# A change to a kernel

A Trainium2 kernel in Tile. Each change is traced through the code before it is run; then its result is given, and at the end why.

## The inputs

From the reference program:

~~~python
D_MODEL = 2048
BATCH = 1
SEQ = 512
DEPTH = 1
N_MIXERS = 4
D_FF = 4 * D_MODEL
NORM_EPS = 1e-6
FNET_GROUPS = 8
FNET_GC = D_MODEL // FNET_GROUPS
CONV_WIDTH = 31
GRID_W = 64
NA_HEADS = 16
NA_HEAD_DIM = D_MODEL // NA_HEADS
NA_WIN_H = 8
NA_WIN_W = 16
NA_QCOLS = 16
NA_KBAND = 2 * NA_WIN_W
S5_GC = 16
S5_GROUPS = D_MODEL // S5_GC
S5_STATE = 64
kernel_name = "hybrid_fnet_conformer_natten_s5_encoder"
~~~

The reference program's inputs, by name, type and shape:

~~~text
x: float32 [1, 512, 2048]
mix_norm: float32 [1, 2048]
fnet_w: float32 [1, 2048, 2048]
fnet_b: float32 [1, 2048]
conv_w_in: float32 [0, 2048, 4096]
conv_b_in: float32 [0, 4096]
conv_w_dw: float32 [0, 31, 2048]
conv_b_dw: float32 [0, 2048]
conv_ln_g: float32 [0, 2048]
conv_ln_b: float32 [0, 2048]
conv_w_out: float32 [0, 2048, 2048]
conv_b_out: float32 [0, 2048]
na_w_qkv: float32 [0, 2048, 6144]
na_q_gain: float32 [0, 128]
na_k_gain: float32 [0, 128]
na_rpb: float32 [0, 16, 15, 31]
na_w_o: float32 [0, 2048, 2048]
s5_w_in: float32 [0, 2048, 2048]
s5_a_re: float32 [0, 2, 128, 64]
s5_a_im: float32 [0, 2, 128, 64]
s5_log_dt: float32 [0, 2, 128]
s5_b_re: float32 [0, 2, 128, 64, 16]
s5_b_im: float32 [0, 2, 128, 64, 16]
s5_c_re: float32 [0, 2, 128, 16, 64]
s5_c_im: float32 [0, 2, 128, 16, 64]
s5_d: float32 [0, 128, 16]
s5_w_glu: float32 [0, 2048, 4096]
mlp_norm: float32 [1, 2048]
mlp_w1: float32 [1, 2048, 8192]
mlp_w2: float32 [1, 8192, 2048]
~~~

## The kernel

This version passes the check below.

~~~python
from contextlib import ExitStack
import numpy as np
import concourse.bass as bass
import concourse.tile as tile
from concourse import mybir
from concourse._compat import with_exitstack
F32 = mybir.dt.float32
F32R = mybir.dt.float32r
AF = mybir.ActivationFunctionType
ALU = mybir.AluOpType
P = 128
S = 512
D = 2048
DFF = 8192
G = 8
GC = D // G
EPS = 1e-6
NP = 258
NQ = 256
NT = P + 2 + P
NF = D // P
NE = 8
ZR = 40
POOL_ADDS = (0, 1, 2, 4, 6, 8, 10, 12)
AHEAD = 3
ORDERED = (mybir.EngineType.PE, mybir.EngineType.Activation, mybir.EngineType.DVE, mybir.EngineType.Pool)
ORTHO = 1.0 / float(np.sqrt(S * GC))
_A = np.arange(128)
_B = np.r_[128, 255:128:-1]
_GROUPS = np.arange(G)[:, None] * GC
_COLS = (_GROUPS[:, :, None] + np.stack([_A, _B])[None]).ravel()
_HALF = np.arange(128)
_FIRST = np.r_[_HALF, 128, 256 - _HALF[1:]]
_ORDER = np.r_[_FIRST, S - _FIRST[1:], 256]
_C1 = [("cc", P + 1), ("ss", P - 1)]
_C2 = [("tab", 4 * NT), ("zq", 1), ("sx", 1)]
_C3 = [("ex", G * P), ("ones", P)]
def _offsets(parts):
    off, at = {}, 0
    for name, n in parts:
        off[name] = at
        at += n
    return off, at
def _constants():
    c = np.arange(P)
    odd = (c % 2).astype(np.float64)
    cc = np.cos(2 * np.pi * ((c[:, None] * c[None, :]) % GC) / GC)
    cc[0] = 1 - odd
    cc[:, 0] = 1 - odd
    ss = np.sin(2 * np.pi * ((c[:, None] * c[None, :]) % GC) / GC)
    c1 = [cc, odd[:, None], ss[:, 1:]]
    kp = np.r_[_HALF, 128, 0]
    kq = np.r_[128, _HALF[1:]]
    tabs = []
    for t in range(4):
        n = _ORDER.reshape(2, P, 2)[t // 2, :, t % 2, None]
        tabs += [np.cos(2 * np.pi * ((n * kp) % S) / S) * ORTHO, np.sin(2 * np.pi * ((n * kq) % S) / S) * ORTHO]
    zq = np.ones((P, 1))
    zq[0] = 0.0
    sx = np.where((np.arange(P)[:, None] % 16) < G, 1.0, -1.0)
    c2 = [*tabs, zq, sx]
    ex = np.zeros((P, G, P))
    for g in range(G):
        ex[g, g] = odd
        ex[32 + g, g] = odd
    c3 = [ex.reshape(P, G * P), np.ones((P, P))]
    return [np.concatenate(v, 1).astype(np.float32) for v in (c1, c2, c3)]
@with_exitstack
def fnet_mlp_kernel(ctx: ExitStack, tc, xt, xz, g1t, g2t, bt, wl, wx, w1, w2, c1, c2, c3, out):
    nc = tc.nc
    small = ctx.enter_context(tc.tile_pool(name="small", bufs=1))
    wraw = ctx.enter_context(tc.tile_pool(name="wraw", bufs=3))
    wspl = ctx.enter_context(tc.tile_pool(name="wspl", bufs=2))
    tmp = ctx.enter_context(tc.tile_pool(name="tmp", bufs=2))
    ps = ctx.enter_context(tc.tile_pool(name="ps", bufs=8, space=bass.MemoryType.PSUM))
    keep = ctx.enter_context(tc.tile_pool(name="keep", bufs=1))
    def f32(t):
        return t.bitcast(F32)
    def bank():
        return ps.tile([P, 512], F32, name="ps")
    def load_w(src):
        raw = wraw.tile([P, D], F32, name="raw", tag="raw")
        nc.sync.dma_start(out=raw, in_=src)
        return raw
    def w_tiles():
        hi = wspl.tile([P, D], F32R, name="w_hi", tag="w_hi")
        lo = wspl.tile([P, D], F32R, name="w_lo", tag="w_lo")
        return hi, lo
    def split_w(raw, hi=None, lo=None):
        if hi is None:
            hi, lo = w_tiles()
        nc.scalar.copy(out=hi, in_=raw)
        nc.vector.tensor_tensor(out=lo, in0=raw, in1=f32(hi), op=ALU.subtract)
        return hi, lo
    def mm3(out_ps, l_hi, l_lo, r_hi, r_lo, start, stop):
        nc.tensor.matmul(out_ps, l_hi, r_hi, start=start, stop=False)
        nc.tensor.matmul(out_ps, l_hi, r_lo, start=False, stop=False)
        nc.tensor.matmul(out_ps, l_lo, r_hi, start=False, stop=stop)
    def rsqrt(pool, v, shape, tag):
        sq = pool.tile(shape, F32, name=f"sq_{tag}")
        nc.scalar.activation(out=sq, in_=v, func=AF.Sqrt)
        y = pool.tile(shape, F32, name=f"y_{tag}")
        nc.vector.reciprocal(out=y, in_=sq)
        t = pool.tile(shape, F32, name=f"t_{tag}")
        nc.vector.tensor_tensor(out=t, in0=y, in1=y, op=ALU.mult)
        nc.vector.tensor_tensor(out=t, in0=t, in1=v, op=ALU.mult)
        nc.vector.tensor_scalar(out=t, in0=t, scalar1=-0.5, scalar2=1.5, op0=ALU.mult, op1=ALU.add)
        r = pool.tile(shape, F32, name=f"r_{tag}")
        nc.vector.tensor_tensor(out=r, in0=y, in1=t, op=ALU.mult)
        return r
    def in_program_order(first):
        info = mybir.DependencyInfo(mybir.DependencyClass.NoSync, mybir.DependencyReason.DATA)
        ahead = {}
        for ins in nc.cur_bb.bb.instructions[first:]:
            if ins.engine in ORDERED:
                if ins.engine in ahead:
                    tc.add_manual_dep(ins, ahead[ins.engine], info, reason="program order")
                ahead[ins.engine] = ins.name
    start = len(nc.cur_bb.bb.instructions)
    warm = small.tile([P, 1], F32, name="warm")
    nc.vector.memset(warm, 1.0)
    nc.scalar.activation(out=warm, in_=warm, func=AF.Sqrt)
    g1_sb = small.tile([P, NF], F32, name="g1_sb")
    g2_sb = small.tile([P, NF], F32, name="g2_sb")
    b_sb = small.tile([P, NF], F32, name="b_sb")
    ones = small.tile([P, 2], F32, name="ones")
    ones_r = small.tile([P, P], F32R, name="ones_r")
    pq = tc.alloc_tile_pool(name="pq", bufs=1, side="right")
    p_hi = [pq.tile([P, NP], F32R, name=f"p_hi{g}") for g in range(G)]
    p_lo = [pq.tile([P, NP], F32R, name=f"p_lo{g}") for g in range(G)]
    q_hi = [pq.tile([P, NQ], F32R, name=f"q_hi{g}") for g in range(G)]
    q_lo = [pq.tile([P, NQ], F32R, name=f"q_lo{g}") for g in range(G)]
    xs = pq.tile([P, NP], F32R, name="xs")
    wxs = pq.tile([P, D], F32R, name="wxs")
    ph = tc.alloc_tile_pool(name="ph", bufs=1, side="right")
    ph2 = tc.alloc_tile_pool(name="ph2", bufs=2, side="right")
    o1, n1 = _offsets(_C1)
    o2, n2 = _offsets(_C2)
    o3, n3 = _offsets(_C3)
    c1_sb = ph.tile([P, n1], F32, name="c1_sb")
    c2_sb = ph.tile([P, n2], F32, name="c2_sb")
    ex_r = ph.tile([P, G * P], F32R, name="ex_r")
    x1 = [keep.tile([P, S], F32, name=f"x1_{f}") for f in range(NF)]
    xz_sb = ph.tile([P, 2 * S + 2], F32, name="xz_sb")
    z8 = ph.tile([P, S], F32R, name="z8")
    wx_raw = wraw.tile([P, D], F32, name="wx_raw", tag="raw")
    nc.scalar.dma_start(out=c1_sb, in_=c1)
    nc.scalar.dma_start(out=g1_sb, in_=g1t)
    nc.scalar.dma_start(out=xz_sb[0:ZR], in_=xz)
    for f in range(NF):
        nc.sync.dma_start(out=x1[f], in_=xt[f * P:(f + 1) * P, :])
    nc.vector.memset(f32(ex_r), 0.0)
    nc.vector.memset(f32(z8), 0.0)
    nc.vector.memset(ones, 1.0)
    nc.vector.memset(wx_raw, 0.0)
    nc.gpsimd.dma_start(out=ex_r[0:ZR], in_=c3[0:ZR, o3["ex"]:o3["ex"] + G * P])
    for t in [*p_hi, *p_lo, xs]:
        nc.gpsimd.memset(f32(t)[:, 257:NP], 0.0)
    nc.sync.dma_start(out=c2_sb, in_=c2)
    for o in (0, 32, 64):
        nc.sync.dma_start(out=wx_raw[o:o + 2 * G, :], in_=wx)
    ccx = c1_sb[:, o1["cc"]:o1["cc"] + P + 1]
    ssx = c1_sb[:, o1["ss"]:o1["ss"] + P - 1]
    tab = c2_sb[:, o2["tab"]:o2["tab"] + 4 * NT]
    zq = c2_sb[:, o2["zq"]:o2["zq"] + 1]
    sx = c2_sb[:, o2["sx"]:o2["sx"] + 1]
    def chunk(v, t):
        return v.rearrange("p (h k q) -> p h q k", h=2, q=2)[:, t // 2, t % 2]
    H = D // 2
    raw = ph.tile([P, G, 4, 256], F32, name="raw")
    acc = tmp.tile([P, 2, S], F32, name="acc", tag="tmp")
    squared = {}
    def square(f):
        sq = ph2.tile([P, S], F32, name="sq", tag="s", bufs=4)
        nc.scalar.activation(out=sq, in_=x1[f], func=AF.Square)
        squared[f] = sq
        part = int(f not in POOL_ADDS)
        eng = nc.vector if part else nc.gpsimd
        mine = [i for i in range(NF) if (i not in POOL_ADDS) == part]
        if f == mine[1]:
            eng.tensor_tensor(out=acc[:, part], in0=squared[mine[0]], in1=sq, op=ALU.add)
        elif f > mine[1]:
            eng.tensor_tensor(out=acc[:, part], in0=acc[:, part], in1=sq, op=ALU.add)
    def fold_channels(g):
        xa, xb = x1[2 * g], x1[2 * g + 1]
        s = ph2.tile([P, S], F32, name="s", tag="s", bufs=4)
        ee = ph2.tile([P, S], F32, name="ee")
        oo = ph2.tile([P, S], F32, name="oo")
        ga = g1_sb[:, 2 * g:2 * g + 1]
        nc.scalar.mul(out=s, in_=xb, mul=g1_sb[:, 2 * g + 1:2 * g + 2])
        nc.vector.scalar_tensor_tensor(out=oo, in0=xa, scalar=ga, in1=s, op0=ALU.mult, op1=ALU.subtract)
        nc.vector.scalar_tensor_tensor(out=ee, in0=xa, scalar=ga, in1=s, op0=ALU.mult, op1=ALU.add)
        return ee, oo
    def selfpaired():
        z0, z1 = xz_sb[0:ZR, 0:S], xz_sb[0:ZR, S:2 * S]
        zh = ph2.tile([P, S], F32R, name="zh", tag="s", bufs=4)
        nc.scalar.mul(out=z1, in_=z1, mul=xz_sb[0:ZR, 2 * S + 1:2 * S + 2])
        nc.vector.scalar_tensor_tensor(
            out=z0, in0=z0, scalar=xz_sb[0:ZR, 2 * S:2 * S + 1], in1=z1, op0=ALU.mult, op1=ALU.subtract
        )
        nc.scalar.copy(out=zh[32:ZR], in_=z0[32:ZR])
        nc.vector.tensor_tensor(out=z8[32:ZR], in0=z0[32:ZR], in1=f32(zh)[32:ZR], op=ALU.subtract)
        nc.scalar.copy(out=z8[0:G], in_=z0[0:G])
    def channel_dft(g, ee, oo):
        banks = [bank(), bank()]
        for t in range(4):
            o = (t % 2) * 256 + P + 1
            nc.tensor.matmul(banks[t // 2][:, o:o + P - 1], chunk(oo, t), ssx, start=True, stop=True)
        for t in range(4):
            o = (t % 2) * 256
            pb = banks[t // 2]
            nc.tensor.matmul(pb[:, o:o + P + 1], chunk(ee, t), ccx, start=True, stop=False)
            nc.tensor.matmul(pb[:, o:o + P], chunk(z8, t), ex_r[:, g * P:(g + 1) * P], start=False, stop=True)
        return banks
    def keep_raw(g, banks):
        for h, copy in enumerate((nc.vector.tensor_copy, nc.scalar.copy)):
            copy(out=raw[:, g, 2 * h:2 * h + 2], in_=banks[h].rearrange("p (t k) -> p t k", t=2))
    def square_sums():
        vp = bank()[:, :8]
        for t in range(4):
            for part in range(2):
                nc.tensor.matmul(
                    vp[:, 2 * t:2 * t + 2], chunk(acc[:, part], t), ones, start=part == 0, stop=part == 1
                )
        return vp
    def scale_tables(vp, f):
        mv = ph.tile([P, 4], F32, name="mv")
        nc.vector.tensor_scalar(
            out=mv, in0=vp.rearrange("p (t k) -> p t k", k=2)[:, :, 0], scalar1=1.0 / D, scalar2=EPS,
            op0=ALU.mult, op1=ALU.add,
        )
        folded[f] = fold(f)
        r1 = rsqrt(ph, mv, [P, 4], "r1")
        for t in range(4):
            ts = tab[:, t * NT:(t + 1) * NT]
            nc.vector.tensor_scalar(out=ts, in0=ts, scalar1=r1[:, t:t + 1], scalar2=None, op0=ALU.mult)
    def parity_products(lhs, lo, width):
        bk = bank()
        outs = bk[:, 0:width], bk[:, width:2 * width]
        for odd in (1, 0):
            for t in (odd, 3 - odd):
                nc.tensor.matmul(outs[odd], lhs(t), tab[:, t * NT + lo:t * NT + lo + width], start=t < 2, stop=t >= 2)
        return outs
    def cos_columns(even, odd):
        full = ph2.tile([P, NP], F32, name="full", tag="ee")
        nc.vector.tensor_tensor(out=full[:, 0:P], in0=even[:, 0:P], in1=odd[:, 0:P], op=ALU.add)
        nc.vector.tensor_tensor(out=full[:, P + 1:256], in0=even[:, 1:P], in1=odd[:, 1:P], op=ALU.subtract)
        nc.vector.tensor_tensor(
            out=full[:, P:257:P], in0=even[:, P:P + 2], in1=odd[:, P:P + 2], op=ALU.subtract
        )
        return full[:, :257]
    def sin_columns(even, odd):
        full = ph2.tile([P, NP], F32, name="full", tag="oo")
        nc.vector.tensor_tensor(out=full[:, 0:P], in0=odd, in1=even, op=ALU.add)
        nc.vector.tensor_tensor(out=full[:, P:256], in0=odd, in1=even, op=ALU.subtract)
        return full[:, :256]
    def odd_columns(odd_ps):
        odd = ph2.tile([P, P + 2], F32, name="odd", tag="s", bufs=4)[:, :odd_ps.shape[1]]
        nc.scalar.copy(out=odd, in_=odd_ps)
        return odd
    def position_dft(g):
        cp = parity_products(lambda t: raw[:, g, t, 0:P], 0, P + 2)
        sp = parity_products(lambda t: raw[:, g, t, P:], P + 2, P)
        return cp, sp
    def position_columns(cp, sp):
        c_odd, s_odd = odd_columns(cp[1]), odd_columns(sp[1])
        return cos_columns(cp[0], c_odd), sin_columns(sp[0], s_odd)
    def position_split(g, fp, fq):
        nc.scalar.copy(out=p_hi[g][:, :257], in_=fp)
        nc.scalar.mul(out=q_hi[g], in_=fq, mul=zq)
        nc.vector.tensor_tensor(out=p_lo[g][:, :257], in0=fp, in1=f32(p_hi[g])[:, :257], op=ALU.subtract)
        nc.vector.scalar_tensor_tensor(out=q_lo[g], in0=fq, scalar=zq, in1=f32(q_hi[g]), op0=ALU.mult, op1=ALU.subtract)
    def split_wx():
        nc.scalar.copy(out=wxs, in_=wx_raw)
        nc.gpsimd.tensor_tensor(out=wxs[64:128], in0=wx_raw[64:128], in1=f32(wxs)[64:128], op=ALU.subtract)
    def fold(f):
        if f >= NF:
            raw_w = load_w(w1[f - NF])
            return raw_w[:, :H], raw_w[:, H:]
        raw_w = load_w(wl[f])
        fw = tmp.tile([P, H], F32, name="fold", tag="tmp")
        nc.vector.tensor_tensor(out=fw, in0=raw_w[:, :H], in1=raw_w[:, H:], op=ALU.add)
        nc.vector.tensor_tensor(out=raw_w[:, :H], in0=raw_w[:, :H], in1=raw_w[:, H:], op=ALU.subtract)
        return fw, raw_w[:, :H]
    def split_high(f, src):
        hi, lo = w_tiles()
        w = src[0].shape[1]
        for i, part in enumerate(src):
            nc.scalar.copy(out=hi[:, i * w:(i + 1) * w], in_=part)
        return hi, lo
    def split_low(src, hi, lo, i):
        w = src[0].shape[1]
        cs = slice(i * w, (i + 1) * w)
        nc.vector.tensor_tensor(out=lo[:, cs], in0=src[i], in1=f32(hi[:, cs]), op=ALU.subtract)
    channels = {}
    pending = {}
    def emit_dft(g):
        pending[g] = channel_dft(g, *channels.pop(g))
    for g in range(G):
        square(2 * g)
        channels[g] = fold_channels(g)
        square(2 * g + 1)
        if g == 0:
            selfpaired()
        if g >= AHEAD:
            keep_raw(g - AHEAD, pending.pop(g - AHEAD))
        if g == G - 1:
            vp = square_sums()
        emit_dft(g)
    nc.gpsimd.dma_start(out=ones_r, in_=c3[:, o3["ones"]:o3["ones"] + P])
    folded = {}
    scale_tables(vp, 0)
    for g in sorted(pending):
        keep_raw(g, pending.pop(g))
    w_split = {}
    banks_f = (bank(), bank())
    def linear_p(f, gs, mp):
        hi, lo = w_split[f]
        for g in gs:
            cs = slice(g * P, (g + 1) * P)
            mm3(mp[:, :NP], hi[:, cs], lo[:, cs], p_hi[g], p_lo[g], g == 0, False)
    def linear_x(f, mp):
        nc.tensor.matmul(mp[:, :NP], wxs[:, f * P:(f + 1) * P], xs, start=False, stop=True)
    def linear_q(f, gs, mq):
        hi, lo = w_split[f]
        for g in gs:
            cs = slice(H + g * P, H + (g + 1) * P)
            mm3(mq[:, :NQ], hi[:, cs], lo[:, cs], q_hi[g], q_lo[g], g == 0, g == G - 1)
    mp, mq = banks_f
    xcol = ph.tile([P, 4, 16, G], F32, name="xcol")
    src = raw[:, :, :, P].rearrange("p g t -> p t g").unsqueeze(2)
    nc.vector.tensor_copy(out=xcol, in_=src.broadcast_to([P, 4, 16, G]))
    even, odd = parity_products(lambda t: xcol[:, t].rearrange("p a b -> p (a b)"), 0, P + 2)
    pend = {g: position_dft(g) for g in range(2)}
    cols = {}
    for g in range(G + 1):
        if g < G:
            cols[g] = position_columns(*pend.pop(g))
        if g == 0:
            w_split[0] = split_high(0, folded[0])
            for i in range(2):
                split_low(folded[0], *w_split[0], i)
        if g == 0:
            full = cos_columns(even, odd_columns(odd))
            nc.scalar.mul(out=xs[:, :257], in_=full, mul=sx)
            nc.vector.scalar_tensor_tensor(
                out=xs[32:64, :257], in0=full[32:64], scalar=sx[32:64], in1=f32(xs)[32:64, :257], op0=ALU.mult, op1=ALU.subtract
            )
        if g == 2:
            folded[1] = fold(1)
        if g == 4:
            w_split[1] = split_high(1, folded[1])
        if g == 5:
            for i in range(2):
                split_low(folded[1], *w_split[1], i)
        if g == 6:
            split_wx()
        if g:
            position_split(g - 1, *cols.pop(g - 1))
        if g + 2 < G:
            pend[g + 2] = position_dft(g + 2)
        if g:
            linear_p(0, [g - 1], mp)
            linear_q(0, [g - 1], mq)
    linear_x(0, mp)
    nc.sync.dma_start(out=g2_sb, in_=g2t)
    nc.sync.dma_start(out=b_sb, in_=bt)
    ph2.release()
    ph.release()
    hp_pool = ctx.enter_context(tc.tile_pool(name="hs", bufs=1))
    h_hi = [hp_pool.tile([P, S], F32R, name=f"h_hi{f}") for f in range(NF)]
    h_lo = [hp_pool.tile([P, S], F32R, name=f"h_lo{f}") for f in range(NF)]
    sqacc = hp_pool.tile([P, S], F32, name="sqacc")
    def evacuate(f, mp, mq):
        bf = b_sb[:, f:f + 1]
        xx = x1[f]
        both = bass.AP(tensor=mp.tensor, offset=mp.offset, ap=[mp.ap[0], (1, 2), (1, 256)])
        xv = xx.rearrange("p (t k) -> p t k", t=2)
        yield nc.vector.scalar_tensor_tensor(out=xv, in0=both, scalar=bf, in1=xv, op0=ALU.add, op1=ALU.add)
        yield nc.vector.tensor_tensor(out=xx[:, 1:256], in0=xx[:, 1:256], in1=mq[:, 1:256], op=ALU.subtract)
        yield nc.vector.tensor_tensor(out=xx[:, 256:511], in0=xx[:, 256:511], in1=mq[:, 1:256], op=ALU.add)
        yield nc.scalar.mul(out=h_hi[f], in_=xx, mul=g2_sb[:, f:f + 1])
    folded[2] = fold(2)
    for f in range(NF):
        if f:
            mp, mq = bank(), bank()
            linear_p(f, range(G), mp)
            linear_x(f, mp)
            linear_q(f, range(G), mq)
        n = f + 2
        w_split[n] = split_high(n, folded[n])
        ev = evacuate(f, mp, mq)
        next(ev)
        split_low(folded[n], *w_split[n], 0)
        next(ev)
        split_low(folded[n], *w_split[n], 1)
        for _ in ev:
            pass
        if f + 3 < NF + 2:
            folded[f + 3] = fold(f + 3)
    pq.release()
    for f in range(NF):
        nc.vector.scalar_tensor_tensor(
            out=h_lo[f], in0=x1[f], scalar=g2_sb[:, f:f + 1], in1=f32(h_hi[f]), op0=ALU.mult, op1=ALU.subtract
        )
    waiting = [bank(), bank()]
    for j in range(2):
        hi, lo = w_split[NF + j]
        for f in range(NF):
            cs = slice(f * P, (f + 1) * P)
            nc.tensor.matmul(waiting[j], hi[:, cs], h_hi[f], start=f == 0, stop=False)
            nc.tensor.matmul(waiting[j], lo[:, cs], h_hi[f], start=False, stop=False)
    for j in range(2):
        hi = w_split[NF + j][0]
        for f in range(NF):
            nc.tensor.matmul(waiting[j], hi[:, f * P:(f + 1) * P], h_lo[f], start=False, stop=f == NF - 1)
    in_program_order(start)
    ml = ctx.enter_context(tc.tile_pool(name="ml", bufs=1, side="right"))
    def mlp_norm_scale():
        sq = tmp.tile([P, 2, S], F32R, name="sq", tag="tmp")
        sq_hi, sq_lo = sq[:, 0], sq[:, 1]
        nc.scalar.copy(out=sq_hi, in_=sqacc)
        nc.vector.tensor_tensor(out=sq_lo, in0=sqacc, in1=f32(sq_hi), op=ALU.subtract)
        rp = bank()
        nc.tensor.matmul(rp, ones_r, sq_hi, start=True, stop=False)
        nc.tensor.matmul(rp, ones_r, sq_lo, start=False, stop=True)
        v = sqacc
        nc.vector.tensor_scalar(out=v, in0=rp, scalar1=1.0 / D, scalar2=EPS, op0=ALU.mult, op1=ALU.add)
        return rsqrt(ml, v, [P, S], "r2")
    for f in range(NF):
        if f == 0:
            nc.scalar.activation(out=sqacc, in_=x1[f], func=AF.Square)
        else:
            sqf = tmp.tile([P, 2, S], F32, name="sqf", tag="tmp")[:, 0]
            nc.scalar.activation(out=sqf, in_=x1[f], func=AF.Square)
            nc.vector.tensor_tensor(out=sqacc, in0=sqacc, in1=sqf, op=ALU.add)
    def mlp1_matmuls(j):
        hi, lo = split_w(load_w(w1[j]))
        hp = bank()
        for f in range(NF):
            cs = slice(f * P, (f + 1) * P)
            mm3(hp, hi[:, cs], lo[:, cs], h_hi[f], h_lo[f], f == 0, f == NF - 1)
        return hp
    a_hi = [None] * 8
    a_lo = [None] * 8
    def mlp1_activation(jj, hp, r2):
        ra = tmp.tile([P, 2, S], F32, name="ra", tag="tmp")
        rel, act = ra[:, 0], ra[:, 1]
        nc.vector.scalar_tensor_tensor(out=rel, in0=hp, scalar=0.0, in1=r2, op0=ALU.max, op1=ALU.mult)
        nc.vector.tensor_tensor(out=act, in0=rel, in1=rel, op=ALU.mult)
        a_hi[jj] = ml.tile([P, S], F32R, name=f"a_hi{jj}")
        a_lo[jj] = ml.tile([P, S], F32R, name=f"a_lo{jj}")
        nc.scalar.copy(out=a_hi[jj], in_=act)
        nc.vector.tensor_tensor(out=a_lo[jj], in0=act, in1=f32(a_hi[jj]), op=ALU.subtract)
    r2 = None
    for e in range(NE):
        for jj in range(8):
            if e or jj >= len(waiting):
                hp = mlp1_matmuls(e * 8 + jj)
                if r2 is None:
                    waiting.append(hp)
                    r2 = mlp_norm_scale()
                    for i, hp in enumerate(waiting):
                        mlp1_activation(i, hp, r2)
                else:
                    mlp1_activation(jj, hp, r2)
        for dp in range(8):
            hi, lo = split_w(load_w(w2[e * 8 + dp]))
            yp = [bank(), bank()]
            last = e == NE - 1 and dp == 7
            order = [(k, u) for u in range(2) for k in range(8)] if last else [(k, u) for k in range(8) for u in range(2)]
            for k, u in order:
                cs = slice(k * 256 + u * P, k * 256 + (u + 1) * P)
                mm3(yp[u], hi[:, cs], lo[:, cs], a_hi[k], a_lo[k], k == 0, k == 7)
            for u in range(2):
                d = dp * 2 + u
                nc.vector.tensor_tensor(out=x1[d], in0=x1[d], in1=yp[u], op=ALU.add)
                if e == NE - 1:
                    nc.sync.dma_start(out=out[d * P:(d + 1) * P, :], in_=x1[d])
def kernel(**inputs):
    import concourse.bacc as bacc
    from concourse.bass_utils import run_bass_kernel_spmd
    x = np.asarray(inputs["x"])[0]
    wf = np.asarray(inputs["fnet_w"])[0][:, _COLS]
    w1 = np.asarray(inputs["mlp_w1"])[0][_COLS]
    w2 = np.asarray(inputs["mlp_w2"])[0][:, _COLS]
    g1 = np.asarray(inputs["mix_norm"])[0]
    xt = x.T[:, _ORDER]
    wf4 = wf.reshape(G, GC, NF, P)
    c1, c2, c3 = _constants()
    xz = np.zeros((ZR, 2 * S + 2), x.dtype)
    for o in (0, 32):
        xz[o:o + G] = np.concatenate([xt[0::GC], xt[128::GC], g1[0::GC, None], g1[128::GC, None]], 1)
    arrays = {
        "xt": xt[_COLS],
        "xz": xz,
        "g1t": g1[_COLS].reshape(NF, P).T,
        "g2t": np.asarray(inputs["mlp_norm"])[0][_COLS].reshape(NF, P).T,
        "bt": np.asarray(inputs["fnet_b"])[0][_COLS].reshape(NF, P).T,
        "wl": np.stack([wf4[:, _A], wf4[:, _B]]).transpose(3, 2, 0, 1, 4).reshape(NF, P, D),
        "wx": np.concatenate([wf[0::GC], wf[128::GC]]),
        "w1": w1.reshape(NF, P, DFF // P, P).transpose(2, 1, 0, 3).reshape(DFF // P, P, D),
        "w2": w2.reshape(NE, 8, P, 8, 256).transpose(0, 3, 2, 1, 4).reshape(NE * 8, P, D),
        "c1": c1,
        "c2": c2,
        "c3": c3,
    }
    arrays = {f"in_{k}": np.ascontiguousarray(v) for k, v in arrays.items()}
    nc = bacc.Bacc("TRN2", target_bir_lowering=False, num_devices=1)
    args = [
        nc.dram_tensor(k, v.shape, mybir.dt.from_np(v.dtype), kind="ExternalInput").ap()
        for k, v in arrays.items()
    ]
    args.append(nc.dram_tensor("out_0", (D, S), F32, kind="ExternalOutput").ap())
    with tile.TileContext(nc) as tc:
        fnet_mlp_kernel(tc, *args)
    res = run_bass_kernel_spmd(nc, [arrays], core_ids=[0]).results[0]["out_0"]
    full = np.empty((S, D), np.float32)
    full[np.ix_(_ORDER, _COLS)] = res.T
    return full[None]
~~~

## The check

Each version is built for the chip and then run in the instruction-level simulator with its race detector on. The run must end, and the outputs must be finite and agree with the reference within bounds. A version can fail by a data race, a semaphore race, a deadlock, NaN or inf, wrong values, a read of memory that it has not written, or a refusal by the build. The simulator fills memory that was never written with NaN and refuses most reads of bytes that still belong to an earlier tile. Tile gives a tile its slot at its first write; tiles of one tag take their slots in the order in which the code first writes them, while other ready work may be reordered; a deadlock over slots is found when the kernel is built. The race detector takes semaphore waits and drains, with what follows from them, as order. Queue order serves between TensorE's matmuls and transposes, except in the row-tile case below; on another engine it does not order a compute instruction's write after an earlier compute instruction's read, whatever the distance. It also counts as data races, when nothing orders them, two engines on one PSUM bank and 32-partition quadrant, reads included; two matmuls from different row tiles of one tiling mode into one bank and quadrant; and two Pool instructions in which different Q7 cores both read or both write the same 16 partitions, the cores being counted from each operand's start partition. A wait on an engine's compute instruction covers its earlier compute instructions. Most reads of SBUF or PSUM bytes last written under another tensor's name are refused, padding included.

## Change 1, to the kernel above

~~~diff
--- before.py
+++ after.py
@@ -22,7 +22,11 @@
 NE = 8
 ZR = 40
 POOL_ADDS = (0, 1, 2, 4, 6, 8, 10, 12)
-AHEAD = 3
+AHEAD = 2
+WARM = 22
+EARLY = (6,)
+PACE = 2
+RAW_V = (1, 3)
 ORDERED = (mybir.EngineType.PE, mybir.EngineType.Activation, mybir.EngineType.DVE, mybir.EngineType.Pool)
 ORTHO = 1.0 / float(np.sqrt(S * GC))
 _A = np.arange(128)
@@ -120,6 +124,11 @@
     warm = small.tile([P, 1], F32, name="warm")
     nc.vector.memset(warm, 1.0)
     nc.scalar.activation(out=warm, in_=warm, func=AF.Sqrt)
+    idle = small.tile([P, P], F32, name="idle")
+    nc.vector.memset(idle, 0.0)
+    idle_ps = bank()
+    for _ in range(WARM):
+        nc.tensor.matmul(idle_ps[:, :P], idle, idle, start=True, stop=True)
     g1_sb = small.tile([P, NF], F32, name="g1_sb")
     g2_sb = small.tile([P, NF], F32, name="g2_sb")
     b_sb = small.tile([P, NF], F32, name="b_sb")
@@ -144,9 +153,9 @@
     xz_sb = ph.tile([P, 2 * S + 2], F32, name="xz_sb")
     z8 = ph.tile([P, S], F32R, name="z8")
     wx_raw = wraw.tile([P, D], F32, name="wx_raw", tag="raw")
-    nc.scalar.dma_start(out=c1_sb, in_=c1)
     nc.scalar.dma_start(out=g1_sb, in_=g1t)
     nc.scalar.dma_start(out=xz_sb[0:ZR], in_=xz)
+    nc.scalar.dma_start(out=c1_sb, in_=c1)
     for f in range(NF):
         nc.sync.dma_start(out=x1[f], in_=xt[f * P:(f + 1) * P, :])
     nc.vector.memset(f32(ex_r), 0.0)
@@ -171,19 +180,19 @@
     acc = tmp.tile([P, 2, S], F32, name="acc", tag="tmp")
     squared = {}
     def square(f):
-        sq = ph2.tile([P, S], F32, name="sq", tag="s", bufs=4)
-        nc.scalar.activation(out=sq, in_=x1[f], func=AF.Square)
-        squared[f] = sq
+        squared[f] = ph2.tile([P, S], F32, name="sq", tag="sq", bufs=3)
+        nc.scalar.activation(out=squared[f], in_=x1[f], func=AF.Square)
+    def add_square(f):
         part = int(f not in POOL_ADDS)
         eng = nc.vector if part else nc.gpsimd
         mine = [i for i in range(NF) if (i not in POOL_ADDS) == part]
         if f == mine[1]:
-            eng.tensor_tensor(out=acc[:, part], in0=squared[mine[0]], in1=sq, op=ALU.add)
+            eng.tensor_tensor(out=acc[:, part], in0=squared[mine[0]], in1=squared[f], op=ALU.add)
         elif f > mine[1]:
-            eng.tensor_tensor(out=acc[:, part], in0=acc[:, part], in1=sq, op=ALU.add)
+            eng.tensor_tensor(out=acc[:, part], in0=acc[:, part], in1=squared[f], op=ALU.add)
     def fold_channels(g):
         xa, xb = x1[2 * g], x1[2 * g + 1]
-        s = ph2.tile([P, S], F32, name="s", tag="s", bufs=4)
+        s = ph2.tile([P, S], F32, name="s", tag="s")
         ee = ph2.tile([P, S], F32, name="ee")
         oo = ph2.tile([P, S], F32, name="oo")
         ga = g1_sb[:, 2 * g:2 * g + 1]
@@ -193,14 +202,12 @@
         return ee, oo
     def selfpaired():
         z0, z1 = xz_sb[0:ZR, 0:S], xz_sb[0:ZR, S:2 * S]
-        zh = ph2.tile([P, S], F32R, name="zh", tag="s", bufs=4)
         nc.scalar.mul(out=z1, in_=z1, mul=xz_sb[0:ZR, 2 * S + 1:2 * S + 2])
         nc.vector.scalar_tensor_tensor(
             out=z0, in0=z0, scalar=xz_sb[0:ZR, 2 * S:2 * S + 1], in1=z1, op0=ALU.mult, op1=ALU.subtract
         )
-        nc.scalar.copy(out=zh[32:ZR], in_=z0[32:ZR])
-        nc.vector.tensor_tensor(out=z8[32:ZR], in0=z0[32:ZR], in1=f32(zh)[32:ZR], op=ALU.subtract)
-        nc.scalar.copy(out=z8[0:G], in_=z0[0:G])
+        nc.scalar.copy(out=z8[0:ZR], in_=z0)
+        nc.vector.tensor_tensor(out=z8[32:ZR], in0=z0[32:ZR], in1=f32(z8)[32:ZR], op=ALU.subtract)
     def channel_dft(g, ee, oo):
         banks = [bank(), bank()]
         for t in range(4):
@@ -213,7 +220,8 @@
             nc.tensor.matmul(pb[:, o:o + P], chunk(z8, t), ex_r[:, g * P:(g + 1) * P], start=False, stop=True)
         return banks
     def keep_raw(g, banks):
-        for h, copy in enumerate((nc.vector.tensor_copy, nc.scalar.copy)):
+        for h in range(2):
+            copy = nc.vector.tensor_copy if h == 0 and g in RAW_V else nc.scalar.copy
             copy(out=raw[:, g, 2 * h:2 * h + 2], in_=banks[h].rearrange("p (t k) -> p t k", t=2))
     def square_sums():
         vp = bank()[:, :8]
@@ -231,9 +239,12 @@
         )
         folded[f] = fold(f)
         r1 = rsqrt(ph, mv, [P, 4], "r1")
-        for t in range(4):
+        for t in (1, 0, 2, 3):
             ts = tab[:, t * NT:(t + 1) * NT]
-            nc.vector.tensor_scalar(out=ts, in0=ts, scalar1=r1[:, t:t + 1], scalar2=None, op0=ALU.mult)
+            if t % 3:
+                nc.vector.tensor_scalar(out=ts, in0=ts, scalar1=r1[:, t:t + 1], scalar2=None, op0=ALU.mult)
+            else:
+                nc.scalar.mul(out=ts, in_=ts, mul=r1[:, t:t + 1])
     def parity_products(lhs, lo, width):
         bk = bank()
         outs = bk[:, 0:width], bk[:, width:2 * width]
@@ -241,8 +252,8 @@
             for t in (odd, 3 - odd):
                 nc.tensor.matmul(outs[odd], lhs(t), tab[:, t * NT + lo:t * NT + lo + width], start=t < 2, stop=t >= 2)
         return outs
-    def cos_columns(even, odd):
-        full = ph2.tile([P, NP], F32, name="full", tag="ee")
+    def cos_columns(even, odd, tag="ee"):
+        full = ph2.tile([P, NP], F32, name="full", tag=tag)
         nc.vector.tensor_tensor(out=full[:, 0:P], in0=even[:, 0:P], in1=odd[:, 0:P], op=ALU.add)
         nc.vector.tensor_tensor(out=full[:, P + 1:256], in0=even[:, 1:P], in1=odd[:, 1:P], op=ALU.subtract)
         nc.vector.tensor_tensor(
@@ -255,7 +266,7 @@
         nc.vector.tensor_tensor(out=full[:, P:256], in0=odd, in1=even, op=ALU.subtract)
         return full[:, :256]
     def odd_columns(odd_ps):
-        odd = ph2.tile([P, P + 2], F32, name="odd", tag="s", bufs=4)[:, :odd_ps.shape[1]]
+        odd = ph2.tile([P, P + 2], F32, name="odd", tag="sq", bufs=3)[:, :odd_ps.shape[1]]
         nc.scalar.copy(out=odd, in_=odd_ps)
         return odd
     def position_dft(g):
@@ -275,7 +286,7 @@
         nc.gpsimd.tensor_tensor(out=wxs[64:128], in0=wx_raw[64:128], in1=f32(wxs)[64:128], op=ALU.subtract)
     def fold(f):
         if f >= NF:
-            raw_w = load_w(w1[f - NF])
+            raw_w = load_w(w1[f - NF + len(EARLY)])
             return raw_w[:, :H], raw_w[:, H:]
         raw_w = load_w(wl[f])
         fw = tmp.tile([P, H], F32, name="fold", tag="tmp")
@@ -297,16 +308,22 @@
     def emit_dft(g):
         pending[g] = channel_dft(g, *channels.pop(g))
     for g in range(G):
-        square(2 * g)
+        if g == 0:
+            square(0)
         channels[g] = fold_channels(g)
-        square(2 * g + 1)
         if g == 0:
             selfpaired()
+        else:
+            add_square(2 * g - 2)
+            add_square(2 * g - 1)
+            square(2 * g)
+        square(2 * g + 1)
         if g >= AHEAD:
             keep_raw(g - AHEAD, pending.pop(g - AHEAD))
-        if g == G - 1:
-            vp = square_sums()
         emit_dft(g)
+    add_square(NF - 2)
+    add_square(NF - 1)
+    vp = square_sums()
     nc.gpsimd.dma_start(out=ones_r, in_=c3[:, o3["ones"]:o3["ones"] + P])
     folded = {}
     scale_tables(vp, 0)
@@ -329,19 +346,19 @@
     mp, mq = banks_f
     xcol = ph.tile([P, 4, 16, G], F32, name="xcol")
     src = raw[:, :, :, P].rearrange("p g t -> p t g").unsqueeze(2)
-    nc.vector.tensor_copy(out=xcol, in_=src.broadcast_to([P, 4, 16, G]))
-    even, odd = parity_products(lambda t: xcol[:, t].rearrange("p a b -> p (a b)"), 0, P + 2)
     pend = {g: position_dft(g) for g in range(2)}
+    w_split[0] = split_high(0, folded[0])
     cols = {}
     for g in range(G + 1):
         if g < G:
             cols[g] = position_columns(*pend.pop(g))
         if g == 0:
-            w_split[0] = split_high(0, folded[0])
+            nc.vector.tensor_copy(out=xcol, in_=src.broadcast_to([P, 4, 16, G]))
+            even, odd = parity_products(lambda t: xcol[:, t].rearrange("p a b -> p (a b)"), 0, P + 2)
             for i in range(2):
                 split_low(folded[0], *w_split[0], i)
-        if g == 0:
-            full = cos_columns(even, odd_columns(odd))
+        if g == 3:
+            full = cos_columns(even, odd_columns(odd), "s")
             nc.scalar.mul(out=xs[:, :257], in_=full, mul=sx)
             nc.vector.scalar_tensor_tensor(
                 out=xs[32:64, :257], in0=full[32:64], scalar=sx[32:64], in1=f32(xs)[32:64, :257], op0=ALU.mult, op1=ALU.subtract
@@ -369,8 +386,17 @@
     ph.release()
     hp_pool = ctx.enter_context(tc.tile_pool(name="hs", bufs=1))
     h_hi = [hp_pool.tile([P, S], F32R, name=f"h_hi{f}") for f in range(NF)]
-    h_lo = [hp_pool.tile([P, S], F32R, name=f"h_lo{f}") for f in range(NF)]
     sqacc = hp_pool.tile([P, S], F32, name="sqacc")
+    early = tc.alloc_tile_pool(name="early", bufs=1)
+    w_early = {}
+    hp_early = {}
+    todo = []
+    def early_products(n):
+        for _ in range(min(n, len(todo))):
+            j, f = todo.pop(0)
+            cs = slice(f * P, (f + 1) * P)
+            nc.tensor.matmul(hp_early[j], w_early[j][0][:, cs], h_hi[f], start=f == 0, stop=False)
+            nc.tensor.matmul(hp_early[j], w_early[j][1][:, cs], h_hi[f], start=False, stop=False)
     def evacuate(f, mp, mq):
         bf = b_sb[:, f:f + 1]
         xx = x1[f]
@@ -387,6 +413,7 @@
             linear_p(f, range(G), mp)
             linear_x(f, mp)
             linear_q(f, range(G), mq)
+            early_products(PACE)
         n = f + 2
         w_split[n] = split_high(n, folded[n])
         ev = evacuate(f, mp, mq)
@@ -396,26 +423,41 @@
         split_low(folded[n], *w_split[n], 1)
         for _ in ev:
             pass
+        if f in EARLY:
+            j = EARLY.index(f)
+            hi_j = early.tile([P, D], F32R, name=f"e_hi{j}")
+            lo_j = early.tile([P, D], F32R, name=f"e_lo{j}")
+            w_early[j] = split_w(load_w(w1[j]), hi_j, lo_j)
+            hp_early[j] = bank()
+            todo += [(j, i) for i in range(f)]
+        todo += [(j, f) for j in w_early]
         if f + 3 < NF + 2:
             folded[f + 3] = fold(f + 3)
     pq.release()
+    hl_pool = ctx.enter_context(tc.tile_pool(name="hl", bufs=1, side="right"))
+    h_lo = [hl_pool.tile([P, S], F32R, name=f"h_lo{f}") for f in range(NF)]
     for f in range(NF):
         nc.vector.scalar_tensor_tensor(
             out=h_lo[f], in0=x1[f], scalar=g2_sb[:, f:f + 1], in1=f32(h_hi[f]), op0=ALU.mult, op1=ALU.subtract
         )
-    waiting = [bank(), bank()]
+    early_products(len(todo))
+    waiting = [*hp_early.values()]
+    w_hi = [w_early[j][0] for j in range(len(EARLY))]
     for j in range(2):
         hi, lo = w_split[NF + j]
+        hp = bank()
         for f in range(NF):
             cs = slice(f * P, (f + 1) * P)
-            nc.tensor.matmul(waiting[j], hi[:, cs], h_hi[f], start=f == 0, stop=False)
-            nc.tensor.matmul(waiting[j], lo[:, cs], h_hi[f], start=False, stop=False)
-    for j in range(2):
-        hi = w_split[NF + j][0]
+            nc.tensor.matmul(hp, hi[:, cs], h_hi[f], start=f == 0, stop=False)
+            nc.tensor.matmul(hp, lo[:, cs], h_hi[f], start=False, stop=False)
+        waiting.append(hp)
+        w_hi.append(hi)
+    for hp, hi in zip(waiting, w_hi):
         for f in range(NF):
-            nc.tensor.matmul(waiting[j], hi[:, f * P:(f + 1) * P], h_lo[f], start=False, stop=f == NF - 1)
+            nc.tensor.matmul(hp, hi[:, f * P:(f + 1) * P], h_lo[f], start=False, stop=f == NF - 1)
+    early.release()
     in_program_order(start)
-    ml = ctx.enter_context(tc.tile_pool(name="ml", bufs=1, side="right"))
+    ml = ctx.enter_context(tc.tile_pool(name="ml", bufs=1))
     def mlp_norm_scale():
         sq = tmp.tile([P, 2, S], F32R, name="sq", tag="tmp")
         sq_hi, sq_lo = sq[:, 0], sq[:, 1]
~~~

### Trace

**Step 1. The diff in order.**
- Constants: `AHEAD` 3→2; `WARM`, `EARLY=(6,)`, `PACE`, `RAW_V` are new.
- `idle` [128,128] F32 joins `small`; 22 matmuls write bank tile `idle_ps`.
- The `c1_sb` DMA moves behind `g1_sb` and `xz_sb`.
- Squares use tag `sq` (3 slots); `s` drops to the default 2; adds move to `add_square`.
- `selfpaired` loses `zh` and copies into `z8[0:ZR]`.
- `keep_raw` uses ACT, except half 0 of g=1 and g=3.
- Tables t=0 and t=3 are scaled on ACT.
- `cos_columns` takes a tag; `odd` uses `sq`.
- `fold` loads `w1[f-NF+1]`.
- The channel loop is reordered and `square_sums` follows it.
- `xcol` is copied after `position_columns(0)`; its columns are consumed at g==3.
- `h_lo` moves to right pool `hl`; left pool `early` holds `e_hi0/e_lo0`; `ml` moves left.
- `waiting` grows to 3.

**Step 2. Does the DFT phase fit SBUF?** Bytes per partition, 32-byte padding.
- `small`: 32+512+3·64+32+512 = 1280. `wraw` 24576, `wspl` 32768, `tmp` 8192, `keep` 32768. Left total is 99584.
- `pq`: 16·1056 + 16·1024 + 1056 + 8192 = 42528.
- `ph`: c1 1024, c2 4160, ex_r 4096, xz 4128, z8 2048, raw 32768, mv 32, rsqrt tiles 128, xcol 2048 = 50432.
- `ph2`: ee 2, oo 2, s 2, sq 3, so 9·2048 = 18432.
- The sum is 210976. The Trainium skill's SBUF page gives 224 KiB less 16 KiB of scratch, about 212992. About 1,900 bytes remain, so it fits narrowly.

**Step 3. Do the later phases fit?**
- Linear: 99584 + `hs` 34816 + `early` 16384 + `pq` 42528 = 193312.
- MLP: 99584 + 34816 + `ml` (16·2048 + 4·2048 = 40960) + `hl` 32768 = 208128, which leaves about 4,700 bytes.
- Pool stacks: `early` is topmost on the left at `early.release()`, and `ml` opens afterwards. `pq` has gone before `hl` opens on the right. Both orders are last-in, first-out.

**Step 4. Are the warm-up matmuls legal?** `nc.vector.memset(idle, 0.0)` writes all 128×128 before the reads. The output is 512 bytes of one bank, F32 into PSUM, and nobody reads it. The bank's next writer is another matmul on the same full row tile, and TensorE queue order covers that.

**Step 5. Can the three `sq` slots deadlock?** Within each engine `in_program_order` follows the code, so a cycle needs a slot whose last reader comes later in the code.
- g=0: sq0 and sq1 are written.
- g=1: `add_square(0)` does nothing; `add_square(1)` reads sq0 and sq1 into `acc[:,0]`. Then sq2 and sq3 are written.
- g=2: `add_square(2)` frees sq2. For f=3, `mine` is [3,5,7,9,11,13,14,15], so sq3 stays live. sq4 and sq5 take the other two slots: exactly three live.
- g=3: `add_square(5)` writes `acc[:,1]` from sq3 and sq5, freeing them.
- g=7: sq12 and sq13 are added, then sq14 and sq15 written. After the loop both are added before `square_sums()` reads `acc`.
Every square is added once. Later `odd` tiles have two live at most, since DVE consumes them at once.

**Step 6. Tags `s`, `ee`, `oo`.** In `fold_channels`, `s` dies at its two DVE reads. At g==3 the `xs` columns take an `s` slot, last used in g=7's fold, and are read immediately. In the position loop `ee` holds `full` of g-1 and g, two of two. The overlapping third tile is the one sent to `s`, so no writer waits on a later reader.

**Step 7. Is `z8` right?** `nc.scalar.copy(out=z8[0:ZR], in_=z0)` writes rows 0–39. Rows 8–31 of `xz` are zero, gammas included, so the copy gives zeros there. Rows 32–39 then become `z0 - round(z0)` elementwise in place, with both inputs starting at partition 32. Rows 0–7 hold the high part. Rows 40–127 keep the memset zero. The values equal the former ones.

**Step 8. PSUM banks in the first half.** With `AHEAD` 2, g=2 first drains g=0; four channel banks stay pending, and `vp` makes five. In the position phase the `xcol` bank lives until g==3. At g=1: cp2, sp2, cp3, sp3, xcol, mp, mq = 7 of 8. At g=2, `position_columns(2)` frees two before `position_dft(4)` takes two: 7 again. At g=3 `cos_columns` releases the xcol bank. Names `even` and `odd` are rebound nowhere between in the outer scope.

**Step 9. ACT additions.** `nc.scalar.mul(out=ts, in_=ts, mul=r1[:, t:t+1])` is in place on F32 SBUF with a [P,1] scale, the affine operand ScalarE provides. `r1` is written by DVE earlier; Tile sets the wait. All four t are visited once. `keep_raw` reads PSUM on ACT, and Tile serialises same-bank accesses across engines. `xcol` is still copied after g=6 and g=7 are kept.

**Step 10. Does the early group read only written `h_hi`?** At f=6 `todo` becomes (0,0)…(0,6); `for _ in ev` has already issued `h_hi[6]`. At f=7 it pops 0 and 1, then adds 7. Lengths after f=7…12 are 6,5,4,3,2,1; from f=13 one is popped and one added. At f=15 it pops (0,14) and adds (0,15), which the final call takes. The first pop has `start` true. The bank belongs to this group alone, so starts in mp and mq leave its bits intact.

**Step 11. Slots for the early weights.** At f=6 `split_low` of fold 8 has freed its raw tile, so `load_w(w1[0])` finds one of three slots. `e_hi0/e_lo0` have their own slots. `w_split[8]` follows the last use of `w_split[6]`. Nothing circular appears.

**Step 12. Index mapping into the MLP.** `fold(16)` loads `w1[1]` and `fold(17)` loads `w1[2]`; early is `w1[0]`. `waiting` is therefore blocks 0,1,2, and `w_hi` matches under `zip`. Each group gets hi·hi, lo·hi, hi·lo with `stop` at f=15. At jj=3, 3>=3 runs block 3 and appends it; activations take indices 0–3; jj=4 gives 4>=4. No block is skipped or doubled. Four banks plus `rp` make five.

**Step 13. Reused memory.** `h_lo` lands over `pq` bytes and each tile is fully written by DVE before the PE reads. `ml` tiles over `early` are also fully written first. Tile orders those writes behind the readers of released pools.

**Step 14. Weighing.** No step leaves a fault. The riskiest new access is the early product's read of `h_hi`, closed by `todo += [(j, f) for j in w_early]` standing after the loop over `ev`. The narrowest resource is the DFT-phase SBUF total, about 1,900 bytes under the limit. The forecast is a pass; the residual risk is a build refusal over space.

Verdict before the run: it passes the check (chance of passing: 87 in 100).

### Result

The version passed the check.

## Why change 1 passed

A near version deadlocked:

~~~text
DeadlockException: Deadlock detected!
Tile raw_802 (needed by I-803, InstDMACopy from kernel.py::87) is waiting for a slot of tag 'raw' (without tag= or offset=, a tile's tag is its name) of pool 'wraw' (bufs=3); all of that tag's slots are held by raw_573, raw_787, wx_raw_170.
Tile full_611 (needed by I-612, InstTensorTensor from kernel.py::257) is waiting for a slot of tag 'ee' of pool 'ph2' (bufs=2); all of that tag's slots are held by full_566, full_602.
If the tiles on a line above must be live at the same time, raise bufs= for their tag or give some of them another tag.
  line 557, in kernel: with tile.TileContext(nc) as tc:
~~~

From that version to this one:

~~~diff
--- before.py
+++ after.py
@@ -253,6 +253,6 @@
                 nc.tensor.matmul(outs[odd], lhs(t), tab[:, t * NT + lo:t * NT + lo + width], start=t < 2, stop=t >= 2)
         return outs
-    def cos_columns(even, odd):
-        full = ph2.tile([P, NP], F32, name="full", tag="ee")
+    def cos_columns(even, odd, tag="ee"):
+        full = ph2.tile([P, NP], F32, name="full", tag=tag)
         nc.vector.tensor_tensor(out=full[:, 0:P], in0=even[:, 0:P], in1=odd[:, 0:P], op=ALU.add)
         nc.vector.tensor_tensor(out=full[:, P + 1:256], in0=even[:, 1:P], in1=odd[:, 1:P], op=ALU.subtract)
@@ -359,5 +359,5 @@
                 split_low(folded[0], *w_split[0], i)
         if g == 3:
-            full = cos_columns(even, odd_columns(odd))
+            full = cos_columns(even, odd_columns(odd), "s")
             nc.scalar.mul(out=xs[:, :257], in_=full, mul=sx)
             nc.vector.scalar_tensor_tensor(
~~~

The most fragile place is the moved `xcol` result. In the original kernel, `cos_columns` for it ran at `g == 0`, when only `cols[0]` held an `ee` tile. The change moves it to `g == 3`. There `position_columns` has just made the `full` of group 3, while that of group 2 is live until `position_split(g - 1, ...)`, which stands later in the same iteration. Both slots of `ee` are taken.

The near version asked for a third `ee` tile there. Its message says so: `full_611` waits for `ee`, held by `full_566` and `full_602`. These are likely the xcol tile and those of groups 2 and 3. `in_program_order` keeps the releasing DVE and ACT reads behind the blocked write, so the slot could never free.

The `raw` line likely follows from this. `raw_573` is likely the tile of `fold(1)`, read last at `g == 5`, and `wx_raw_170` is read at `g == 6`. Both come after the block.

Passing `"s"` closes it. That tag has two slots, was last used by `fold_channels(7)`, and is read at once by the `xs` operations. The rule comes from the stated slot behaviour and the message: tiles of one tag share `bufs` slots, and a waiting first write needs an earlier tile's last reader to run.

On a chip. No chip run of this version is shown, and a pass in the simulator leaves that open.

The trace in hindsight. The forecast was right. Step 6 decided it: "`ee` holds `full` of g-1 and g, two of two", with "the overlapping third tile" sent to `s`. That is exactly the cycle in the near version's message.

The recounts agree: 210976 and 208128 bytes per partition, 7 PSUM banks, 3 live `sq` tiles, and `todo` lengths 6, 5, 4, 3, 2, 1 after `f` = 7 to 12.

The pass settles the doubts over the narrow space total, slot deadlock and the unwritten-read risk. Step 14 named the `h_hi` read as riskiest, although the near run shows the `ee` slot was the place where a small difference failed.

To carry over. When a consumer is moved to a later trip of a software-pipelined loop whose engines are held in program order, count the live tiles of its tag at the new place, including those whose last reader stands later in the same trip.
